# A change to a kernel

A Trainium2 kernel in Tile. Each change is traced through the code before it is run; then its result is given, and at the end why.

## The inputs

From the reference program:

~~~python
D_MODEL = 1024
BATCH = 1
SEQ = 512
DEPTH = 2
N_MIXERS = 2
SB_HEADS = 16
SB_HEAD_DIM = D_MODEL // SB_HEADS
SB_BLOCK = 128
RET_HEADS = 4
RET_QK_DIM = D_MODEL // RET_HEADS
RET_V_DIM = 2 * D_MODEL // RET_HEADS
RET_CHUNK = 128
ROPE_BASE = 10000.0
MLP_HIDDEN = 4 * D_MODEL
RMS_EPS = 1e-6
GN_EPS = 1e-6
N_SB_LAYERS = (DEPTH + N_MIXERS - 1) // N_MIXERS
N_RET_LAYERS = DEPTH // N_MIXERS
kernel_name = "hybrid_stickbreaking_retention_trunk"
F32 = jnp.float32
_drawn_inputs = setup_inputs
def setup_inputs(seed: int = 0) -> dict:
    key = jax.random.key(seed)
    ks = jax.random.split(key, 11)
    def w(k, shape, fan_in):
        return jax.random.normal(k, shape, F32) * (fan_in ** -0.5)
    def gain(k, shape):
        return 1.0 + 0.05 * jax.random.normal(k, shape, F32)
    return {
        "x": jax.random.normal(ks[0], (BATCH, SEQ, D_MODEL), F32),
        "w_sb_in": w(ks[1], (N_SB_LAYERS, D_MODEL, 3 * D_MODEL), D_MODEL),
        "w_sb_out": w(ks[2], (N_SB_LAYERS, D_MODEL, D_MODEL), D_MODEL),
        "w_ret_in": w(ks[3], (N_RET_LAYERS, D_MODEL, 6 * D_MODEL), D_MODEL),
        "w_ret_out": w(ks[4], (N_RET_LAYERS, 2 * D_MODEL, D_MODEL), 2 * D_MODEL),
        "g_mix": gain(ks[5], (DEPTH, D_MODEL)),
        "g_mlp": gain(ks[6], (DEPTH, D_MODEL)),
        "w_mlp_up": w(ks[7], (DEPTH, D_MODEL, MLP_HIDDEN), D_MODEL),
        "w_mlp_down": w(ks[8], (DEPTH, MLP_HIDDEN, D_MODEL), MLP_HIDDEN),
        "g_final": gain(ks[9], (D_MODEL,)),
    }
def setup_inputs(seed=0):
    import zlib
    import numpy as np
    out = dict(_drawn_inputs(seed))
    spreads = {}
    factors = {}
    for name, (base, spread) in spreads.items():
        noise = np.random.default_rng([zlib.crc32(name.encode()), seed]).standard_normal(out[name].shape)
        drawn = base * np.exp(spread * noise) if base else spread * noise
        out[name] = __import__('jax').numpy.asarray(drawn.astype(out[name].dtype))
    for name, factor in factors.items():
        out[name] = (out[name] * factor).astype(out[name].dtype)
    return out
~~~

## The kernel

This version passes the check below.

~~~python
from contextlib import ExitStack
import concourse.bass as bass
import concourse.tile as tile
from concourse import mybir
from concourse._compat import with_exitstack
F32 = mybir.dt.float32
F32R = mybir.dt.float32r
AF = mybir.ActivationFunctionType
ALU = mybir.AluOpType
P = 128
D = 1024
S = 512
KT = D // P
NB = S // P
HD = 64
RET_HEADS = 4
RV = 512
EPS = 1e-6
@with_exitstack
def trunk_kernel(
    ctx: ExitStack,
    tc: tile.TileContext,
    xT: bass.AP,
    w_sb_in: bass.AP,
    w_sb_out: bass.AP,
    w_ret_in: bass.AP,
    w_ret_out: bass.AP,
    w_mlp_up: bass.AP,
    w_mlp_down: bass.AP,
    gains: bass.AP,
    eye: bass.AP,
    rot: bass.AP,
    decay: bass.AP,
    out: bass.AP,
):
    nc = tc.nc
    PSUM = bass.MemoryType.PSUM
    const = ctx.enter_context(tc.tile_pool(name="const", bufs=1))
    hp = ctx.enter_context(tc.tile_pool(name="hp", bufs=1))
    wp = ctx.enter_context(tc.tile_pool(name="wp", bufs=4))
    small = ctx.enter_context(tc.tile_pool(name="small", bufs=2))
    ps = ctx.enter_context(tc.tile_pool(name="ps", bufs=2, space=PSUM))
    def bank(name, tag="t"):
        return ps.tile([P, S], F32, tag=tag, name=name, bufs=4 if tag == "a" else 2)
    set_a, set_b = "aaaa", "zztt"
    last_on_pe = []
    def pe(issued):
        if last_on_pe:
            tc.add_manual_dep(
                issued.ins,
                last_on_pe.pop(),
                mybir.DependencyInfo(mybir.DependencyClass.NoSync, mybir.DependencyReason.DATA),
                reason="order on TensorE",
            )
        last_on_pe.append(issued.ins.name)
    def mm(o, a, b, start, stop, **kw):
        pe(nc.tensor.matmul(o, a, b, start=start, stop=stop, **kw))
    def transpose(o, a):
        pe(nc.tensor.transpose(o, a, ident))
    class Steps:
        def __init__(self, gen):
            self.gen, self.value, self.done = gen, None, False
        def go(self, n):
            for _ in range(n):
                if self.done:
                    return
                try:
                    next(self.gen)
                except StopIteration as end:
                    self.value, self.done = end.value, True
        def end(self):
            while not self.done:
                self.go(1)
            return self.value
    def whole(gen):
        return Steps(gen).end()
    def split_act(src_ap, hi, lo, eng=None):
        nc.scalar.copy(hi, src_ap)
        (eng or nc.vector).tensor_tensor(lo, src_ap, hi.bitcast(F32), op=ALU.subtract)
    def load_w(src, a, b, name, home=None, sub=None):
        pool, bufs = home or (wp, 3)
        raw = wp.tile([P, a, b], F32, tag="raw", name=f"raw_{name}", bufs=3)
        nc.sync.dma_start(raw, src)
        hi = pool.tile([P, a, b], F32R, tag="whi", name=f"whi_{name}", bufs=bufs)
        lo = pool.tile([P, a, b], F32R, tag="wlo", name=f"wlo_{name}", bufs=bufs)
        nc.scalar.copy(hi, raw)
        for j in range(min(a, 2)):
            ks = slice(j * a // 2, (j + 1) * a // 2) if a > 1 else slice(0, 1)
            (sub or nc.vector).tensor_tensor(
                lo[:, ks, :], raw[:, ks, :], hi[:, ks, :].bitcast(F32), op=ALU.subtract
            )
        return hi, lo
    def w_rows(w, k0, n, c0, name, home=None):
        return load_w(
            w[k0 * P : (k0 + n) * P, c0 : c0 + 512].rearrange("(k p) c -> p k c", p=P), n, 512, name, home
        )
    def w_cols(w, k0, c0, name, home=None, sub=None):
        return load_w(
            w[k0 * P : (k0 + 8) * P, c0 : c0 + P].rearrange("(k p) c -> p k c", p=P), 8, P, name, home, sub
        )
    def mm3_steps(o, a_hi, a_lo, b_hi, b_lo, start, stop):
        mm(o, a_hi, b_hi, start, False)
        yield
        mm(o, a_hi, b_lo, False, False)
        yield
        mm(o, a_lo, b_hi, False, stop)
        yield
    def mm3(*args):
        whole(mm3_steps(*args))
    def group_steps(w, c0, kt, act, name, tags, token_major=False, unit=2, home=None):
        banks = [bank(f"{name}_{m}", tags[m]) for m in range(4)]
        for k in range(kt):
            ahi, alo = act[k]
            j = k % unit
            if j == 0:
                whi, wlo = w_rows(w, k, unit, c0, f"{name}_{k}", home)
            for m in range(4):
                ms = slice(m * P, (m + 1) * P)
                flags = (k == 0, k == kt - 1)
                if token_major:
                    yield from mm3_steps(
                        banks[m], ahi[:, ms], alo[:, ms], whi[:, j, :], wlo[:, j, :], *flags
                    )
                else:
                    yield from mm3_steps(banks[m], whi[:, j, ms], wlo[:, j, ms], ahi, alo, *flags)
        return banks
    def group(*args, **kw):
        return whole(group_steps(*args, **kw))
    def chain_steps(w, c0, kt, act, name, tag="a", home=None, sub=None):
        o = bank(name, tag)
        for k in range(kt):
            if k % 8 == 0:
                whi, wlo = w_cols(w, k, c0, f"{name}_{k}", home, sub)
            ahi, alo = act[k]
            yield from mm3_steps(o, whi[:, k % 8, :], wlo[:, k % 8, :], ahi, alo, k == 0, k == kt - 1)
        return o
    def chain(*args):
        return whole(chain_steps(*args))
    ident = const.tile([P, P], F32, name="ident")
    gain = const.tile([P, 5, KT], F32, name="gain")
    ones = const.tile([P, P], F32, name="ones")
    nc.vector.memset(ones, 1.0)
    mhalf = const.tile([P, NB], F32, name="mhalf")
    nc.vector.memset(mhalf, -0.5)
    first = const.tile([P, NB], F32, name="first")
    nc.scalar.activation(first, mhalf, AF.Square)
    h = [hp.tile([P, S], F32, name=f"h{k}") for k in range(KT)]
    x = [
        (hp.tile([P, S], F32R, name=f"xhi{k}"), hp.tile([P, S], F32R, name=f"xlo{k}"))
        for k in range(KT)
    ]
    every = slice(0, S)
    class Norm:
        def __init__(self, name):
            self.name = name
            self.ssum = small.tile([P, S], F32, tag="ssum", name=f"ssum_{name}", bufs=1)
        def add(self, k, ts=every):
            sq = self.ssum
            if k > 0:
                sq = small.tile([P, S], F32, tag="sq", name=f"sq_{self.name}_{k}_{ts.start}")
            nc.scalar.activation(sq[:, ts], h[k][:, ts], AF.Square)
            if k == KT - 1:
                self.last = sq
            elif k > 0:
                nc.vector.tensor_tensor(self.ssum[:, ts], self.ssum[:, ts], sq[:, ts], op=ALU.add)
        def blocks(self, part, ts, start, stop):
            for at in range(ts.start, ts.stop, P):
                col = (at - ts.start) // P
                mm(
                    self.ss[:, col : col + 1], part[:, at : at + P], ones[:, 0:1],
                    start and at == ts.start, stop and at == ts.stop - P,
                )
        def begin(self, ts=every):
            self.ss = bank(f"ss_{self.name}_{ts.start}", "z")
            self.blocks(self.ssum, ts, True, False)
        def end(self, ts=every):
            n = f"{self.name}_{ts.start}"
            nb = (ts.stop - ts.start) // P
            self.blocks(self.last, ts, False, True)
            ss = self.ss
            ms = small.tile([P, NB], F32, tag="ms", name=f"ms_{n}")[:, 0:nb]
            nc.vector.tensor_scalar(ms, ss[:, 0:nb], 1.0 / D, EPS, op0=ALU.mult, op1=ALU.add)
            r = small.tile([P, NB], F32, tag="r", name=f"r_{n}")[:, 0:nb]
            nc.gpsimd.tensor_tensor(r, ms, mhalf[:, 0:nb], op=ALU.pow)
            return r
        def broadcast(self, r, tag="t"):
            diag = small.tile([P, NB, P], F32, tag="diag", name=f"diag_{self.name}", bufs=1)
            for b in range(NB):
                nc.vector.tensor_scalar(diag[:, b, :], ident, r[:, b : b + 1], None, op0=ALU.mult)
            rb_ps = bank(f"rbps_{self.name}", tag)
            mm(rb_ps, ones, diag.rearrange("p b c -> p (b c)"), True, True)
            rb = small.tile([P, S], F32, tag="rb", name=f"rb_{self.name}", bufs=1)
            nc.scalar.copy(rb, rb_ps)
            return rb
    def next_x(k, g, norm):
        gk = gain[:, g, k : k + 1]
        xhi, xlo = x[k]
        nc.scalar.activation(xhi, h[k], AF.Copy, scale=gk)
        nc.vector.scalar_tensor_tensor(
            xlo, h[k], gk, xhi.bitcast(F32), op0=ALU.mult, op1=ALU.subtract
        )
        norm.add(k)
    def residual(k, psum):
        nc.vector.tensor_tensor(h[k], psum, h[k], op=ALU.add)
    def sb_layer(norm0, norm1):
        with ExitStack() as st:
            ap = st.enter_context(tc.tile_pool(name="sb", bufs=2, reuse_waits="tile"))
            w = w_sb_in
            halves = slice(0, HD), slice(HD, P)
            place = {3: (0, 0), 2: (1, 0), 0: (1, 3 * P), 1: (1, 4 * P)}
            wide = (4 * P, 6 * P)
            anew = ap.tile([P, 6 * P], F32, name="anew", bufs=1)
            nc.gpsimd.memset(anew, 0.0)
            for end in (3 * P, 4 * P, 6 * P):
                nc.gpsimd.memset(anew[:, end - 1 : end], 1.0)
            qlo = [[ap.tile([P, S], F32R, name=f"qlo{hh}_{j}", bufs=1) for j in range(1 + hh)] for hh in range(2)]
            for hh in range(2):
                for t in qlo[hh]:
                    nc.gpsimd.memset(t[halves[1 - hh], :].bitcast(F32), 0.0)
            identr = ap.tile([P, P], F32R, name="identr", bufs=1)
            edge_mask = ap.tile([P, 2, P], F32R, name="edge_mask", bufs=1)
            masked = ap.tile([P, 6 * P], F32, tag="sg1", name="masked")[:, 0 : 2 * P]
            nc.gpsimd.memset(masked, 0.0)
            nc.gpsimd.affine_select(
                masked, masked, pattern=[[0, 2], [-1, P]], base=0, channel_multiplier=1,
                compare_op=ALU.is_gt, fill=-1e30,
            )
            nc.gpsimd.tensor_copy(edge_mask.rearrange("p b c -> p (b c)"), masked)
            def v_tiles(half, vb):
                v = []
                for b in range(NB):
                    vt = ap.tile([P, 8, 2, HD], F32R, tag="vo", name=f"v_{half}_{b}", bufs=12)
                    src = vb[b].rearrange("p (h e) -> p h e", e=HD)
                    nc.scalar.activation(vt[:, :, 0, :], src, AF.Copy, scale=r[:, b : b + 1])
                    nc.vector.scalar_tensor_tensor(
                        vt[:, :, 1, :], src, r[:, b : b + 1], vt[:, :, 0, :].bitcast(F32),
                        op0=ALU.mult, op1=ALU.subtract,
                    )
                    v.append(vt)
                return v
            chains = [(f"{'qk'[j]}{p}", j * D + p * P) for p in range(8) for j in range(2)]
            staged, qs, ks = {}, {}, {}
            def fetch(c):
                if c >= len(chains):
                    return
                name, c0 = chains[c]
                raw = wp.tile([P, KT, P], F32, tag="raw", name=f"raw_{name}", bufs=3)
                nc.sync.dma_start(raw, w[0:D, c0 : c0 + P].rearrange("(k p) c -> p k c", p=P))
                staged[c] = name, raw
            def convert(c):
                if c >= len(chains):
                    return
                name, raw = staged[c]
                hi = wp.tile([P, KT, P], F32R, tag="whi", name=f"whi_{name}", bufs=3)
                lo = wp.tile([P, KT, P], F32R, tag="wlo", name=f"wlo_{name}", bufs=3)
                nc.scalar.copy(hi, raw)
                for j in range(2):
                    ks = slice(j * KT // 2, (j + 1) * KT // 2)
                    nc.vector.tensor_tensor(
                        lo[:, ks, :], raw[:, ks, :], hi[:, ks, :].bitcast(F32), op=ALU.subtract
                    )
                staged[c] = hi, lo
            def made(c, o):
                p, is_k = divmod(c, 2)
                hi = ap.tile([P, S], F32R, tag="khi" if is_k else "qhi", name=f"hi{c}", bufs=1)
                lo = ap.tile([P, S], F32R, tag="lo", name=f"lo{c}", bufs=1)
                split_act(o, hi, lo)
                both = []
                for hh, rows in enumerate(halves):
                    t = ap.tile(
                        [P, S], F32R, tag=f"{'qk'[is_k]}{hh}", name=f"{'qk'[is_k]}{p}_{hh}",
                        bufs=2 if hh and not is_k else 1,
                    )
                    nc.sync.dma_start(t[halves[0], :].bitcast(F32), hi[rows, :].bitcast(F32))
                    nc.sync.dma_start(
                        t[halves[1], :].bitcast(F32), (lo if is_k else hi)[rows, :].bitcast(F32)
                    )
                    both.append(t)
                    if not is_k:
                        nc.sync.dma_start(
                            qlo[hh][p % 2 if hh else 0][rows, :].bitcast(F32), lo[rows, :].bitcast(F32)
                        )
                if is_k:
                    ks[p] = both, hi
                else:
                    qs[p] = both
            def qk_steps():
                for c in range(2):
                    fetch(c)
                    convert(c)
                for c in range(len(chains)):
                    o = bank(chains[c][0], "a")
                    fetch(c + 2)
                    whi, wlo = staged.pop(c)
                    for k in range(KT):
                        if k == 4:
                            convert(c + 2)
                        yield from mm3_steps(
                            o, whi[:, k, :], wlo[:, k, :], *x[k], k == 0, k == KT - 1
                        )
                    made(c, o)
            def weights_of(s, late):
                p, hh = divmod(s, 2)
                q, (kk, khi) = qs[p][hh], ks[p]
                ql = qlo[hh][p % 2 if hh else 0]
                keep = [ap.tile([P, wide[j]], F32, tag=f"keep{j}", name=f"keep{j}_{s}") for j in range(2)]
                sg = [ap.tile([P, wide[j]], F32, tag=f"sg{j}", name=f"sg{j}_{s}") for j in range(2)]
                for blocks, tag in (((3,), "z"), ((2, 0), "z"), ((1,), "t" if late else "a")):
                    z = bank(f"z{blocks[0]}_{s}", tag)
                    wd = sum(P * (i + 1) for i in blocks)
                    edge = len(blocks) * P
                    mm(
                        z[:, wd - edge : wd], identr, edge_mask[:, 0 : len(blocks), :], True, False,
                        skip_group_check=True,
                    )
                    at = 0
                    for i in blocks:
                        ts = slice(i * P, (i + 1) * P)
                        cols = slice(0, P * (i + 1))
                        o = z[:, at : at + P * (i + 1)]
                        mm(o, q[:, ts], kk[hh][:, cols], False, False, skip_group_check=True)
                        mm(o, ql[:, ts], khi[:, cols], False, True, skip_group_check=True)
                        at += P * (i + 1)
                    j, at = place[blocks[0]]
                    nc.scalar.activation(keep[j][:, at : at + wd], z[:, 0:wd], AF.Sigmoid, scale=-(HD**-0.5))
                    nc.scalar.activation(sg[j][:, at : at + wd], z[:, 0:wd], AF.Sigmoid, scale=HD**-0.5)
                for j in range(2):
                    rev = keep[j][:, ::-1]
                    if j == 0:
                        nc.vector.tensor_tensor_scan(rev, rev, rev, 1.0, ALU.mult, ALU.bypass)
                    else:
                        nc.vector.tensor_tensor_scan(rev, rev, anew[:, ::-1], 1.0, ALU.mult, ALU.max)
                    nc.vector.tensor_tensor(
                        sg[j][:, 0 : wide[j] - 1], sg[j][:, 0 : wide[j] - 1], keep[j][:, 1 : wide[j]],
                        op=ALU.mult,
                    )
                return {i: sg[j][:, at : at + P * (i + 1)] for i, (j, at) in place.items()}
            def turned(s, a):
                parts = []
                for j, (blocks, tag) in enumerate((((0,), "t"), ((1, 3), "t"), ((2,), "z"))):
                    n = f"{s}_{blocks[0]}"
                    t = bank(f"t{n}", tag)
                    at = 0
                    for b in blocks:
                        for i in range(b, NB):
                            transpose(t[:, at : at + P], a[i][:, b * P : (b + 1) * P])
                            at += P
                    ahi = ap.tile([P, at], F32R, tag=f"ahi{j}", name=f"ahi_{n}", bufs=1)
                    alo = ap.tile([P, at], F32R, tag=f"alo{j}", name=f"alo_{n}", bufs=1)
                    split_act(t[:, 0:at], ahi, alo)
                    at = 0
                    for b in blocks:
                        parts.append((b, ahi[:, at : at + S - b * P], alo[:, at : at + S - b * P]))
                        at += S - b * P
                return parts
            def mixed(s, parts, late):
                av = bank(f"av_{s}", "t" if late else "a")
                for at, (b, *both) in enumerate(parts):
                    vt = v[s // 8][b][:, s % 8, :, :].rearrange("p two e -> p (two e)")
                    for j in range(2):
                        mm(av[:, b * P : S], vt, both[j], at == 0 and j == 0, at == NB - 1 and j == 1)
                return av
            o, pair = [], {}
            def summed(s, av):
                p, hh = divmod(s, 2)
                if hh == 0:
                    pair[p] = ap.tile([P, S], F32, tag="oF", name=f"oF{p}", bufs=1)
                low = ap.tile([HD, S], F32, tag="low", name=f"low_{s}", bufs=1)
                nc.scalar.copy(low, av[HD:P, :])
                nc.vector.tensor_tensor(pair[p][halves[hh], :], av[0:HD, :], low, op=ALU.add)
                if hh:
                    ot = ap.tile([P, 2, S], F32R, tag="vo", name=f"o{p}", bufs=12)
                    split_act(pair[p], ot[:, 0, :], ot[:, 1, :], nc.gpsimd if p < 7 else nc.vector)
                    o.append((ot[:, 0, :], ot[:, 1, :]))
            vb = group(w, 2 * D, KT, first_x, "v0", set_a, token_major=True, unit=1)
            nc.gpsimd.tensor_copy(identr, ident)
            v1 = Steps(group_steps(w, 2 * D + 512, KT, x, "v1", set_b, token_major=True))
            norm0.begin()
            r = norm0.end()
            v = [v_tiles(0, vb), None]
            v1.go(32)
            rb = norm0.broadcast(r, "a")
            vb = v1.end()
            for d in range(KT):
                xr = ap.tile([P, S], F32, tag="sg0", name=f"xr{d}")
                nc.vector.scalar_tensor_tensor(
                    xr, h[d], gain[:, 0, d : d + 1], rb, op0=ALU.mult, op1=ALU.mult
                )
                split_act(xr, *x[d])
            v[1] = v_tiles(1, vb)
            fill = Steps(qk_steps())
            fill.go(3 * 24)
            scored, ready = {}, {}
            for s in range(18):
                late = s > 12
                if s == 13:
                    fill.end()
                    fill = Steps(group_steps(w_sb_out, 0, KT, o, "so0", set_a))
                if s < 16:
                    scored[s] = weights_of(s, late)
                if s > 1:
                    av = mixed(s - 2, ready.pop(s - 2), late)
                fill.go((10, 6, 0)[max(s - 15, 0)])
                if s > 1:
                    summed(s - 2, av)
                if 0 < s < 17:
                    ready[s - 1] = turned(s - 1, scored.pop(s - 1))
                fill.go((14, 6, 0)[max(s - 15, 0)])
            for half in range(2):
                banks = fill.end() if half == 0 else group(w_sb_out, 512, KT, o, "so1", set_b)
                for m in range(4):
                    d = half * 4 + m
                    residual(d, banks[m])
                    next_x(d, 1, norm1)
    def mlp(layer, norm, finish, final=None):
        up, down = w_mlp_up[layer], w_mlp_down[layer]
        with ExitStack() as st:
            mp = st.enter_context(tc.tile_pool(name=f"mlp{layer}", bufs=3, reuse_waits="tile"))
            rb = None
            for half in range(2):
                u2 = []
                for gi in range(4):
                    f0 = half * 2048 + gi * 512
                    steps = Steps(
                        group_steps(up, f0, KT, x, f"up{layer}_{half}_{gi}", (set_a, set_b)[gi % 2])
                    )
                    if rb is None:
                        steps.go(28)
                        norm.begin()
                        r = norm.end()
                        steps.go(24)
                        rb = norm.broadcast(r)
                    banks = steps.end()
                    for m in range(4):
                        n = f"{layer}_{half}_{gi}_{m}"
                        u = mp.tile([P, S], F32, tag="u", name=f"u_{n}")
                        nc.vector.scalar_tensor_tensor(
                            u, banks[m], 0.0, rb, op0=ALU.max, op1=ALU.mult
                        )
                        sq = mp.tile([P, S], F32, tag="usq", name=f"usq_{n}")
                        nc.scalar.activation(sq, u, AF.Square)
                        uhi = mp.tile([P, S], F32R, tag="uhi", name=f"uhi_{n}", bufs=16)
                        ulo = mp.tile([P, S], F32R, tag="ulo", name=f"ulo_{n}", bufs=16)
                        split_act(sq, uhi, ulo)
                        u2.append((uhi, ulo))
                rows = down[half * 2048 : (half + 1) * 2048, :]
                home = mp, 2
                for dg in range(2):
                    name = f"dn{layer}_{half}_{dg}"
                    if half == 0 or dg == 0:
                        banks = group(rows, dg * 512, 16, u2, name, (set_a, set_b)[dg], home=home)
                        for m in range(4):
                            d = dg * 4 + m
                            residual(d, banks[m])
                            if half == 1:
                                finish(d)
                    elif final is None:
                        for d in range(4, 8):
                            residual(d, chain(rows, d * P, 16, u2, f"{name}_{d}", "t", home))
                            finish(d)
                    else:
                        final(rows, u2, name, home)
    def ret_layer(norm0, norm1):
        w = w_ret_in
        with ExitStack() as st:
            rp = st.enter_context(tc.tile_pool(name="ret", bufs=2, reuse_waits="tile"))
            cs = rp.tile([P, 2, S], F32, name="cs", bufs=1)
            nc.scalar.dma_start(cs, rot)
            crs = rp.tile([P, 2, S], F32, name="crs", bufs=1)
            def rotated_steps(c0, name):
                t1 = yield from chain_steps(w, c0, KT, x, f"{name}1", "a")
                t2 = yield from chain_steps(w, c0 + P, KT, x, f"{name}2", "a")
                c, s = crs[:, 0, :], crs[:, 1, :]
                parts = []
                for j, (u1, u2, op) in enumerate(((c, s, ALU.subtract), (s, c, ALU.add))):
                    f1 = rp.tile([P, S], F32, tag="f1", name=f"{name}f1_{j}")
                    f2 = rp.tile([P, S], F32, tag="f2", name=f"{name}f2_{j}")
                    nc.vector.tensor_tensor(f1, t1, u1, op=ALU.mult)
                    nc.vector.tensor_tensor(f2, t2, u2, op=ALU.mult)
                    nc.vector.tensor_tensor(f1, f1, f2, op=op)
                    hi = rp.tile([P, S], F32R, tag=f"{name[0]}hi{j}", name=f"{name}hi{j}", bufs=1)
                    lo = rp.tile([P, S], F32R, tag=f"{name[0]}lo{j}", name=f"{name}lo{j}", bufs=1)
                    split_act(f1, hi, lo)
                    parts.append((hi, lo))
                return parts
            def values(hd, vb):
                v = []
                for b in range(NB):
                    vhi = rp.tile([P, RV], F32R, tag=f"vhi{b}", name=f"vhi{hd}_{b}", bufs=1)
                    vlo = rp.tile([P, RV], F32R, tag=f"vlo{b}", name=f"vlo{hd}_{b}", bufs=1)
                    nc.scalar.activation(vhi, vb[b], AF.Copy, scale=r[:, b : b + 1])
                    nc.vector.scalar_tensor_tensor(
                        vlo, vb[b], r[:, b : b + 1], vhi.bitcast(F32), op0=ALU.mult, op1=ALU.subtract
                    )
                    v.append((vhi, vlo))
                return v
            def scores(hd, q, k, dec):
                out_s = []
                for b in range(NB):
                    wd = S - b * P
                    js = slice(b * P, (b + 1) * P)
                    z = bank(f"rs{hd}_{b}", "a")
                    for j in range(2):
                        mm3(
                            z[:, 0:wd], k[j][0][:, js], k[j][1][:, js],
                            q[j][0][:, b * P : S], q[j][1][:, b * P : S], j == 0, j == 1,
                        )
                    f = rp.tile([P, S], F32, tag="sf", name=f"sf{hd}_{b}")[:, 0:wd]
                    nc.vector.tensor_tensor(f, z[:, 0:wd], dec[:, 0:wd], op=ALU.mult)
                    hi = rp.tile([P, S - b * P], F32R, tag=f"shi{b}", name=f"shi{hd}_{b}", bufs=1)
                    lo = rp.tile([P, S - b * P], F32R, tag=f"slo{b}", name=f"slo{hd}_{b}", bufs=1)
                    split_act(f, hi, lo)
                    out_s.append((hi, lo))
                return out_s
            def mixed(hd, i, sc, v):
                ob = bank(f"ro{hd}_{i}", "a")
                for b in range(i + 1):
                    cols = slice((i - b) * P, (i - b + 1) * P)
                    mm3(ob, sc[b][0][:, cols], sc[b][1][:, cols], v[b][0], v[b][1], b == 0, b == i)
                st6 = small.tile([P, 6], F32, tag="st6", name=f"st6_{hd}_{i}")
                nc.vector.bn_stats(st6, ob)
                mv = small.tile([P, 2], F32, tag="mv", name=f"mv_{hd}_{i}")
                nc.vector.bn_aggr(mv, st6)
                ve = small.tile([P, 1], F32, tag="ve", name=f"ve_{hd}_{i}")
                nc.vector.tensor_scalar(ve, mv[:, 1:2], EPS, None, op0=ALU.add)
                rstd = small.tile([P, 1], F32, tag="rstd", name=f"rstd_{hd}_{i}")
                nc.gpsimd.tensor_tensor(rstd, ve, mhalf[:, 0:1], op=ALU.pow)
                y = rp.tile([P, RV], F32, tag="y", name=f"y{hd}_{i}", bufs=4)
                nc.vector.tensor_scalar(y, ob, mv[:, 0:1], rstd, op0=ALU.subtract, op1=ALU.mult)
                return y
            def gated(hd, i, y, gb):
                gt = rp.tile([P, RV], F32, tag="gate", name=f"gate{hd}_{i}", bufs=2)
                nc.scalar.activation(gt, gb[i], AF.Silu, scale=r[:, i : i + 1])
                nc.vector.tensor_tensor(y, y, gt, op=ALU.mult)
            def turned(hd, i, y, parts, tag):
                yt = bank(f"yt{hd}_{i}", tag)
                for e in range(4):
                    transpose(yt[:, e * P : (e + 1) * P], y[:, e * P : (e + 1) * P])
                ts = slice(i * P, (i + 1) * P)
                split_act(yt.rearrange("p (e t) -> p e t", e=4), parts[0][:, :, ts], parts[1][:, :, ts])
            def out_steps(hd, parts, half):
                act = [(parts[0][:, e, :], parts[1][:, e, :]) for e in range(4)]
                rows = w_ret_out[hd * RV : (hd + 1) * RV, :]
                banks = yield from group_steps(
                    rows, half * 512, 4, act, f"rout{hd}_{half}", (set_a, set_b)[half]
                )
                for m in range(4):
                    d = half * 4 + m
                    residual(d, banks[m])
                    if hd == RET_HEADS - 1:
                        next_x(d, 3, norm1)
            before = ahead = None
            for hd in range(RET_HEADS):
                dec = rp.tile([P, S], F32, tag="dec", name=f"dec{hd}", bufs=1)
                nc.scalar.dma_start(dec, decay[:, hd, :])
                qs = ahead or Steps(rotated_steps(hd * 256, f"q{hd}"))
                ahead = None
                if hd == 0:
                    qs.go(28)
                    norm0.begin()
                    r = norm0.end()
                    qs.go(16)
                    rb = norm0.broadcast(r)
                    for j in range(2):
                        nc.vector.tensor_tensor(crs[:, j, :], cs[:, j, :], rb, op=ALU.mult)
                q = qs.end()
                k = whole(rotated_steps(D + hd * 256, f"k{hd}"))
                v = values(hd, group(w, 2 * D + hd * RV, KT, x, f"rv{hd}", set_b, token_major=True))
                sc = scores(hd, q, k, dec)
                gs = Steps(group_steps(w, 4 * D + hd * RV, KT, x, f"rg{hd}", set_b, token_major=True))
                y = []
                for i in range(NB):
                    gs.go(20)
                    y.append(mixed(hd, i, sc, v))
                gb = gs.end()
                parts = [
                    rp.tile([P, 4, S], F32R, tag=f"y{part}", name=f"y{part}{hd}") for part in ("hi", "lo")
                ]
                fill = [Steps(out_steps(*before, half)) for half in range(2)] if before else []
                for i in range(NB):
                    gated(hd, i, y[i], gb)
                for i in range(NB):
                    if fill:
                        fill[i // 2].go(20)
                    else:
                        ahead = ahead or Steps(rotated_steps((hd + 1) * 256, f"q{hd + 1}"))
                        ahead.go(10)
                    turned(hd, i, y[i], parts, "zt"[i % 2] if i < 2 else "a")
                    if fill and i % 2:
                        fill[i // 2].end()
                before = hd, parts
            for half in range(2):
                whole(out_steps(*before, half))
    norm = Norm("n0")
    warm = bank("warm")
    for _ in range(9):
        mm(warm[:, 0:P], ones, ones, True, True)
    class FirstX:
        def __getitem__(self, k):
            if k == 0:
                nc.scalar.dma_start(gain, gains)
            nc.sync.dma_start(h[k], xT[k * P : (k + 1) * P, :])
            if k == 2:
                nc.sync.dma_start(ident, eye)
            next_x(k, 0, norm)
            return x[k]
    first_x = FirstX()
    nxt = Norm("n1")
    sb_layer(norm, nxt)
    norm, nxt = nxt, Norm("n2")
    mlp(0, norm, lambda d, n=nxt: next_x(d, 2, n))
    norm, nxt = nxt, Norm("n3")
    ret_layer(norm, nxt)
    norm, nxt = nxt, Norm("n4")
    fin = ctx.enter_context(tc.tile_pool(name="fin", bufs=1))
    osb = fin.tile([P, NB, D], F32, name="osb")
    def last(d, ts):
        n = f"{d}_{ts.start}"
        wd = ts.stop - ts.start
        hg = fin.tile([P, S], F32, tag="hg", name=f"hg{n}", bufs=2)[:, 0:wd]
        nc.vector.tensor_scalar(hg, h[d][:, ts], gain[:, 4, d : d + 1], None, op0=ALU.mult)
        tp = bank(f"ft{n}", "a")[:, 0:wd]
        for b in range(wd // P):
            transpose(tp[:, b * P : (b + 1) * P], hg[:, b * P : (b + 1) * P])
        nc.scalar.copy(
            osb[:, ts.start // P : ts.stop // P, d * P : (d + 1) * P],
            tp.rearrange("p (b c) -> p b c", c=P),
        )
    token_halves = slice(0, S // 2), slice(S // 2, S)
    def final(rows, u2, name, home):
        sums = []
        for th, ts in enumerate(token_halves):
            late = [lambda d=d: last(d, every) for d in range(4)] if th == 0 else sums.pop()
            for d in range(4, 8):
                o = bank(f"{name}_{d}_{th}", "t")[:, 0 : S // 2]
                for k in range(16):
                    if k % 8 == 0:
                        whi, wlo = w_cols(rows, k, d * P, f"{name}_{d}_{th}_{k}", home)
                    uhi, ulo = u2[k]
                    mm3(
                        o, whi[:, k % 8, :], wlo[:, k % 8, :], uhi[:, ts], ulo[:, ts], k == 0, k == 15
                    )
                    if k in (9, 15) and late:
                        late.pop(0)()
                    if d == 7 and k == 14:
                        nxt.begin(ts)
                nc.vector.tensor_tensor(h[d][:, ts], o, h[d][:, ts], op=ALU.add)
                nxt.add(d, ts)
                if d < 7:
                    late.append(lambda d=d, ts=ts: last(d, ts))
            def tokens_out(ts=ts):
                r = nxt.end(ts)
                last(7, ts)
                for b in range(ts.start // P, ts.stop // P):
                    for j in range(2):
                        cols = slice(j * 512, (j + 1) * 512)
                        o = osb[:, b, cols]
                        rb = r[:, b - ts.start // P : b - ts.start // P + 1]
                        if j == 0:
                            nc.vector.tensor_scalar(o, o, rb, None, op0=ALU.mult)
                        else:
                            nc.scalar.activation(o, o, AF.Copy, scale=rb)
                        (nc.sync, nc.scalar)[j].dma_start(out[b * P : (b + 1) * P, cols], o)
            late.append(tokens_out)
            sums.append(late)
        for f in sums.pop():
            f()
    mlp(1, norm, nxt.add, final)
def _constants():
    import numpy as np
    f = np.float32
    half = 128
    lin = (np.arange(half, dtype=f) / f(half - 1)).astype(f)
    inv = (f(1.0) / (10000.0 ** lin.astype(np.float64)).astype(f)).astype(f)
    ang = (np.arange(S, dtype=f)[None, :] * inv[:, None]).astype(f).astype(np.float64)
    rot = np.ascontiguousarray(np.stack([np.cos(ang), np.sin(ang)], axis=1).astype(f))
    lg = np.log1p(-np.exp2(-5.0 - np.arange(RET_HEADS)))
    rel = np.arange(S)[None, :] - np.arange(P)[:, None]
    dec = np.where(
        rel[:, None, :] >= 0, np.exp(lg[None, :, None] * np.maximum(rel, 0)[:, None, :]), 0.0
    ) * (256.0**-0.5)
    return np.eye(P, dtype=f), rot, np.ascontiguousarray(dec.astype(f))
def kernel(x, w_sb_in, w_sb_out, w_ret_in, w_ret_out, g_mix, g_mlp, w_mlp_up, w_mlp_down, g_final):
    import numpy as np
    import concourse.bacc as bacc
    from concourse.bass_utils import run_bass_kernel_spmd
    eye, rot, dec = _constants()
    g = np.stack([np.asarray(a) for a in (g_mix[0], g_mlp[0], g_mix[1], g_mlp[1], g_final)])
    arrays = {
        "xT": np.asarray(x)[0].T,
        "w_sb_in": np.asarray(w_sb_in)[0],
        "w_sb_out": np.asarray(w_sb_out)[0],
        "w_ret_in": np.asarray(w_ret_in)[0],
        "w_ret_out": np.asarray(w_ret_out)[0],
        "w_mlp_up": np.asarray(w_mlp_up),
        "w_mlp_down": np.asarray(w_mlp_down),
        "gains": g.reshape(5, KT, P).transpose(2, 0, 1),
        "eye": eye,
        "rot": rot,
        "decay": dec,
    }
    nc = bacc.Bacc("TRN2", target_bir_lowering=False, num_devices=1)
    ins, args = {}, {}
    for name, a in arrays.items():
        a = np.ascontiguousarray(a)
        ins[f"in_{name}"] = a
        args[name] = nc.dram_tensor(
            f"in_{name}", a.shape, mybir.dt.from_np(a.dtype), kind="ExternalInput"
        ).ap()
    args["out"] = nc.dram_tensor("out_0", (S, D), F32, kind="ExternalOutput").ap()
    with tile.TileContext(nc) as tc:
        trunk_kernel(tc, **args)
    res = run_bass_kernel_spmd(nc, [ins], core_ids=[0])
    return res.results[0]["out_0"].reshape(1, S, D)
~~~

## The check

Each version is built for the chip and then run in the instruction-level simulator with its race detector on. The run must end, and the outputs must be finite and agree with the reference within bounds. A version can fail by a data race, a semaphore race, a deadlock, NaN or inf, wrong values, a read of memory that it has not written, or a refusal by the build. The simulator fills memory that was never written with NaN and refuses most reads of bytes that still belong to an earlier tile. Tile gives a tile its slot at its first write; tiles of one tag take their slots in the order in which the code first writes them, while other ready work may be reordered; a deadlock over slots is found when the kernel is built.

## Change 1, to the kernel above

~~~diff
--- before.py
+++ after.py
@@ -28,6 +28,7 @@
     w_mlp_up: bass.AP,
     w_mlp_down: bass.AP,
     gains: bass.AP,
+    g_final: bass.AP,
     eye: bass.AP,
     rot: bass.AP,
     decay: bass.AP,
@@ -137,7 +138,7 @@
     def chain(*args):
         return whole(chain_steps(*args))
     ident = const.tile([P, P], F32, name="ident")
-    gain = const.tile([P, 5, KT], F32, name="gain")
+    gain = const.tile([P, 4, KT], F32, name="gain")
     ones = const.tile([P, P], F32, name="ones")
     nc.vector.memset(ones, 1.0)
     mhalf = const.tile([P, NB], F32, name="mhalf")
@@ -412,7 +413,7 @@
                     d = half * 4 + m
                     residual(d, banks[m])
                     next_x(d, 1, norm1)
-    def mlp(layer, norm, finish, final=None):
+    def mlp(layer, norm, finish):
         up, down = w_mlp_up[layer], w_mlp_down[layer]
         with ExitStack() as st:
             mp = st.enter_context(tc.tile_pool(name=f"mlp{layer}", bufs=3, reuse_waits="tile"))
@@ -454,12 +455,209 @@
                             residual(d, banks[m])
                             if half == 1:
                                 finish(d)
-                    elif final is None:
+                    else:
                         for d in range(4, 8):
                             residual(d, chain(rows, d * P, 16, u2, f"{name}_{d}", "t", home))
                             finish(d)
+    def mlp_s(layer, norm):
+        up, down = w_mlp_up[layer], w_mlp_down[layer]
+        H = 4
+        with ExitStack() as st:
+            mp = st.enter_context(tc.tile_pool(name=f"mlp{layer}", bufs=2, reuse_waits="tile"))
+            hT = mp.tile([P, NB, D], F32, name="hT", bufs=1)
+            rb = None
+            us = {}
+            left, right = slice(0, 512), slice(512, D)
+            low, high = slice(0, S // 2), slice(S // 2, S)
+            def turn(d):
+                t = bank(f"hT{d}", "a")
+                for b in range(NB):
+                    transpose(t[:, b * P : (b + 1) * P], h[d][:, b * P : (b + 1) * P])
+                nc.scalar.copy(hT[:, :, d * P : (d + 1) * P], t.rearrange("p (b c) -> p b c", c=P))
+            def up_steps(g, tags):
+                nonlocal rb
+                steps = Steps(group_steps(up, g * 512, KT, x, f"up{layer}_{g}", tags))
+                n = 0
+                while not steps.done:
+                    steps.go(1)
+                    n += 1
+                    if g == 0 and n == 28:
+                        norm.begin()
+                        r = norm.end()
+                    if g == 0 and n == 52:
+                        rb = norm.broadcast(r)
+                    if g == 1 and n % 12 == 6:
+                        turn(n // 12)
+                    if not steps.done:
+                        yield
+                banks = steps.value
+                U = mp.tile([P, 4, S], F32, tag="U", name=f"U{layer}_{g}", bufs=3)
+                for m in range(4):
+                    u = mp.tile([P, S], F32, tag="u", name=f"u{layer}_{g}_{m}")
+                    nc.vector.scalar_tensor_tensor(u, banks[m], 0.0, rb, op0=ALU.max, op1=ALU.mult)
+                    nc.scalar.activation(U[:, m, :], u, AF.Square)
+                us[g] = U
+            def quarter(c, i, j, tag, bufs):
+                n = f"{layer}_{c}_{i}{j}"
+                t = mp.tile([P, H, 512], F32, tag=tag, name=f"B{n}", bufs=bufs)
+                return t, down[c * 1024 + i * 512 :, :][0:512, j * 512 : (j + 1) * 512].rearrange(
+                    "(k p) c -> p k c", p=P
+                )
+            pairs = slice(0, 2), slice(2, 4)
+            def load(t, src, **kw):
+                for ks in pairs:
+                    nc.gpsimd.dma_start(t[:, ks, :], src[:, ks, :], **kw)
+            class Chunk:
+                def __init__(self, c):
+                    self.c = c
+                    self.forms = {}
+                    self.B, self.at = {}, {}
+                def bring(self, name, tag="B", bufs=2):
+                    i, j = int(name[0]) - 1, int(name[1]) - 1
+                    self.B[name], self.at[name] = quarter(self.c, i, j, tag, bufs)
+                    load(self.B[name], self.at[name])
+                def split(self, t, tag, name, shape):
+                    hi = mp.tile(shape, F32R, tag=f"{tag}hi", name=f"{name}hi", bufs=3)
+                    lo = mp.tile(shape, F32R, tag=f"{tag}lo", name=f"{name}lo", bufs=3)
+                    split_act(t, hi, lo)
+                    return hi, lo
+                def prep(self, i, j):
+                    ks = pairs[j]
+                    n = f"{layer}_{self.c}_{i}_{j}"
+                    U0, U1 = us[2 * self.c], us[2 * self.c + 1] if i else None
+                    v = nc.vector.tensor_tensor
+                    B = self.B
+                    if j == 0:
+                        if i == 0:
+                            self.bring("11", "T", 1)
+                            self.bring("12")
+                        elif i == 1:
+                            self.S = mp.tile([P, H, 256], F32, tag="S", name=f"S{n}", bufs=1)
+                            self.bring("22")
+                    if i == 0:
+                        a, b = U0[:, ks, low], B["11"][:, ks, :]
+                    elif i == 1:
+                        a, b = self.S[:, ks, :], B["11"][:, ks, :]
+                        v(a, U0[:, ks, high], U1[:, ks, high], op=ALU.subtract)
+                        v(b, b, B["12"][:, ks, :], op=ALU.add)
+                    elif i == 2:
+                        a, b = self.S[:, ks, :], B["11"][:, ks, :]
+                        v(a, a, U0[:, ks, low], op=ALU.subtract)
+                        v(b, b, B["22"][:, ks, :], op=ALU.add)
+                    elif i == 3:
+                        a, b = self.S[:, ks, :], B["22"][:, ks, :]
+                        v(a, a, U1[:, ks, low], op=ALU.add)
+                    elif i == 4:
+                        a, b = U0[:, ks, high], B["12"][:, ks, :]
+                        v(a, U0[:, ks, low], a, op=ALU.subtract)
+                    elif i == 5:
+                        a, b = U1[:, ks, low], B["21"][:, ks, :]
                     else:
-                        final(rows, u2, name, home)
+                        a, b = U1[:, ks, high], B["11"][:, ks, :]
+                    self.forms[i, j] = (
+                        self.split(a, "a", f"a{n}", [P, 2, 256]),
+                        self.split(b, "b", f"b{n}", [P, 2, 512]),
+                    )
+                    if j == 1:
+                        if i == 1:
+                            load(B["12"], self.at["22"], accum_op=ALU.add)
+                        elif i == 2:
+                            load(B["11"], down[self.c * 1024 + 512 :, :][0:512, left].rearrange(
+                                "(k p) c -> p k c", p=P
+                            ), accum_op=ALU.add)
+                        elif i == 4:
+                            self.bring("21")
+                def products(self, i, acc, start, turnwise=False):
+                    def one(k, b):
+                        j, at = divmod(k, 2)
+                        (ahi, alo), (bhi, blo) = self.forms[i, j]
+                        ts = slice(b * P, (b + 1) * P)
+                        o, n = acc[b], 0
+                        for p, q in ((ahi, bhi), (ahi, blo), (alo, bhi)):
+                            mm(
+                                o, p[:, at, ts], q[:, at, :], start and k == 0 and n == 0,
+                                k == H - 1 and n == 2, skip_group_check=True,
+                            )
+                            n += 1
+                            yield
+                    if turnwise:
+                        for b in range(2):
+                            for k in range(H):
+                                yield from one(k, b)
+                    else:
+                        for k in range(H):
+                            for b in range(2):
+                                yield from one(k, b)
+            plan = (
+                ("X", 0, left, 1), ("Z", 1, right, 1), ("X", 0, right, -1), ("Z", 0, right, 1),
+                ("X", 1, right, -1), ("Y", 0, left, 1), ("X", 1, left, 1),
+            )
+            CH = 4
+            chunks = [Chunk(c) for c in range(CH)]
+            def add_up(i, acc):
+                _, half, cols, sign = plan[i]
+                for b in range(2):
+                    at = hT[:, 2 * half + b, cols]
+                    nc.vector.tensor_tensor(at, at, acc[b], op=ALU.add if sign > 0 else ALU.subtract)
+            def down_steps(c):
+                ch, banks = chunks[c], {}
+                for i, (name, *_) in enumerate(plan):
+                    start = name not in banks
+                    if start:
+                        tag = "z" if name == "X" else "t"
+                        banks[name] = [bank(f"{name}{layer}_{c}_{b}", tag) for b in range(2)]
+                    run = ch.products(i, banks[name], start, c == CH - 1 and i == 6)
+                    nxt_c, nxt_i = (ch, i + 1) if i < 6 else (chunks[c + 1] if c + 1 < CH else None, 0)
+                    for n, _ in enumerate(run):
+                        if n in (1, 13) and nxt_c:
+                            nxt_c.prep(nxt_i, n // 12)
+                        yield
+                    add_up(i, banks[name])
+                    if c == CH - 1 and i == 5:
+                        out_tokens(0)
+                if c == CH - 1:
+                    out_tokens(2)
+            def out_tokens(b0):
+                for b in range(b0, b0 + 2):
+                    st6 = small.tile([P, 2, 6], F32, tag="st6", name=f"fst6_{b}")
+                    for j, cols in enumerate((right, left)):
+                        nc.vector.bn_stats(st6[:, j, :], hT[:, b, cols])
+                    mv = small.tile([P, 2], F32, tag="mv", name=f"fmv_{b}")
+                    nc.vector.bn_aggr(mv, st6.rearrange("p j s -> p (j s)"))
+                    ms = small.tile([P, 1], F32, tag="ve", name=f"fms_{b}")
+                    nc.vector.tensor_tensor(ms, mv[:, 0:1], mv[:, 0:1], op=ALU.mult)
+                    nc.vector.scalar_tensor_tensor(ms, mv[:, 1:2], EPS, ms, op0=ALU.add, op1=ALU.add)
+                    r = small.tile([P, 1], F32, tag="rstd", name=f"fr_{b}")
+                    nc.gpsimd.tensor_tensor(r, ms, mhalf[:, 0:1], op=ALU.pow)
+                    for j, cols in enumerate((right, left)):
+                        o = hT[:, b, cols]
+                        nc.vector.scalar_tensor_tensor(
+                            o, o, r, gf[0][:, cols], op0=ALU.mult, op1=ALU.mult
+                        )
+                        (nc.sync, nc.scalar)[j].dma_start(out[b * P : (b + 1) * P, cols], o)
+            gf = []
+            whole(up_steps(0, set_a))
+            whole(up_steps(1, set_b))
+            chunks[0].prep(0, 0)
+            chunks[0].prep(0, 1)
+            for c in range(CH):
+                dn = Steps(down_steps(c))
+                if c + 1 < CH:
+                    for g in (2 * c + 2, 2 * c + 3):
+                        ups = Steps(up_steps(g, set_a))
+                        if g == 2:
+                            ups.go(24)
+                        dn.go(12)
+                        for _ in range(12):
+                            ups.go(6 if g == 2 else 8)
+                            dn.go(6)
+                        ups.end()
+                else:
+                    dn.go(4 * 24)
+                    t = mp.tile([P, H, 256], F32, tag="S", name="gf", bufs=1)
+                    nc.sync.dma_start(t, g_final)
+                    gf.append(t.rearrange("p a b -> p (a b)"))
+                dn.end()
     def ret_layer(norm0, norm1):
         w = w_ret_in
         with ExitStack() as st:
@@ -611,61 +809,8 @@
     mlp(0, norm, lambda d, n=nxt: next_x(d, 2, n))
     norm, nxt = nxt, Norm("n3")
     ret_layer(norm, nxt)
-    norm, nxt = nxt, Norm("n4")
-    fin = ctx.enter_context(tc.tile_pool(name="fin", bufs=1))
-    osb = fin.tile([P, NB, D], F32, name="osb")
-    def last(d, ts):
-        n = f"{d}_{ts.start}"
-        wd = ts.stop - ts.start
-        hg = fin.tile([P, S], F32, tag="hg", name=f"hg{n}", bufs=2)[:, 0:wd]
-        nc.vector.tensor_scalar(hg, h[d][:, ts], gain[:, 4, d : d + 1], None, op0=ALU.mult)
-        tp = bank(f"ft{n}", "a")[:, 0:wd]
-        for b in range(wd // P):
-            transpose(tp[:, b * P : (b + 1) * P], hg[:, b * P : (b + 1) * P])
-        nc.scalar.copy(
-            osb[:, ts.start // P : ts.stop // P, d * P : (d + 1) * P],
-            tp.rearrange("p (b c) -> p b c", c=P),
-        )
-    token_halves = slice(0, S // 2), slice(S // 2, S)
-    def final(rows, u2, name, home):
-        sums = []
-        for th, ts in enumerate(token_halves):
-            late = [lambda d=d: last(d, every) for d in range(4)] if th == 0 else sums.pop()
-            for d in range(4, 8):
-                o = bank(f"{name}_{d}_{th}", "t")[:, 0 : S // 2]
-                for k in range(16):
-                    if k % 8 == 0:
-                        whi, wlo = w_cols(rows, k, d * P, f"{name}_{d}_{th}_{k}", home)
-                    uhi, ulo = u2[k]
-                    mm3(
-                        o, whi[:, k % 8, :], wlo[:, k % 8, :], uhi[:, ts], ulo[:, ts], k == 0, k == 15
-                    )
-                    if k in (9, 15) and late:
-                        late.pop(0)()
-                    if d == 7 and k == 14:
-                        nxt.begin(ts)
-                nc.vector.tensor_tensor(h[d][:, ts], o, h[d][:, ts], op=ALU.add)
-                nxt.add(d, ts)
-                if d < 7:
-                    late.append(lambda d=d, ts=ts: last(d, ts))
-            def tokens_out(ts=ts):
-                r = nxt.end(ts)
-                last(7, ts)
-                for b in range(ts.start // P, ts.stop // P):
-                    for j in range(2):
-                        cols = slice(j * 512, (j + 1) * 512)
-                        o = osb[:, b, cols]
-                        rb = r[:, b - ts.start // P : b - ts.start // P + 1]
-                        if j == 0:
-                            nc.vector.tensor_scalar(o, o, rb, None, op0=ALU.mult)
-                        else:
-                            nc.scalar.activation(o, o, AF.Copy, scale=rb)
-                        (nc.sync, nc.scalar)[j].dma_start(out[b * P : (b + 1) * P, cols], o)
-            late.append(tokens_out)
-            sums.append(late)
-        for f in sums.pop():
-            f()
-    mlp(1, norm, nxt.add, final)
+    norm = nxt
+    mlp_s(1, norm)
 def _constants():
     import numpy as np
     f = np.float32
@@ -685,7 +830,7 @@
     import concourse.bacc as bacc
     from concourse.bass_utils import run_bass_kernel_spmd
     eye, rot, dec = _constants()
-    g = np.stack([np.asarray(a) for a in (g_mix[0], g_mlp[0], g_mix[1], g_mlp[1], g_final)])
+    g = np.stack([np.asarray(a) for a in (g_mix[0], g_mlp[0], g_mix[1], g_mlp[1])])
     arrays = {
         "xT": np.asarray(x)[0].T,
         "w_sb_in": np.asarray(w_sb_in)[0],
@@ -694,7 +839,8 @@
         "w_ret_out": np.asarray(w_ret_out)[0],
         "w_mlp_up": np.asarray(w_mlp_up),
         "w_mlp_down": np.asarray(w_mlp_down),
-        "gains": g.reshape(5, KT, P).transpose(2, 0, 1),
+        "gains": g.reshape(4, KT, P).transpose(2, 0, 1),
+        "g_final": np.broadcast_to(np.asarray(g_final), (P, D)).reshape(P, 4, 256),
         "eye": eye,
         "rot": rot,
         "decay": dec,
~~~

### Trace

1. The diff, hunk by hunk.
- `trunk_kernel` gains a DRAM input `g_final`.
- `gain` shrinks from [P,5,KT] to [P,4,KT].
- `mlp` loses its `final` branch.
- New `mlp_s` has pool `mlp1`, tags `hT`, `U`, `u`, `T`, `B`, `S`, `ahi/alo/bhi/blo`, PSUM tags a, z, t, GpSimd DMAs (some with `accum_op`) and the output.
- The old tail (pool `fin`, `Norm("n4")`, `last`, `final`) goes.
- The host packs four gains and a [128,4,256] `g_final`.

2. Gains. `g.reshape(4, KT, P).transpose(2, 0, 1)` gives [128,4,8], matching the tile. Remaining readers use indices 0 (`sb_layer`, `FirstX`), 1, 2 and 3; `gain[:, 4, ...]` went with `last`. In bounds.

3. Is the seven-product algebra right? Let A11=U0 low, A21=U0 high, A12=U1 low, A22=U1 high, and T=A21-A22.
- i0: X=A11·B11.
- i1: Z=T(B11+B12).
- i2: X += (T-A11)(B11+B12+B22).
- i3: Z += (T-A11+A12)B22.
- i4: X += (A11-A21)(B12+B22).
- i5: Y=A12·B21.
- i6: X += A22(B11+B12+B22+B21).

Following `plan`: top right gets -X(i2)+Z(i3) = A11B12+A12B22. Bottom right gets Z(i1)-X(i4) = A21B12+A22B22. Top left gets X(i0)+Y. Bottom left gets X(i6) = A21B11+A22B21. All four are the wanted blocks.

4. Do in-place operands hold the right version? B11 becomes B11+B12 at prep 1 and gains B22 at prep 2; B21 is then added by DMA after `prep(2,1)`. Prep 6 reads it. B12 gains B22 by DMA after `prep(1,1)`, whose DVE reads precede it in code, and prep 4 reads it. U0 high is overwritten only at prep 4, after prep 1 read it; U0 low stays intact. The order holds per pair slice too, because both pairs are read before each accumulate.

5. Accumulating DMAs. The Trainium skill's DMA page allows accumulate only from GpSimd, and warns that nothing holds the bytes between its read and its write. The issuer is `nc.gpsimd.dma_start`, and the two pair slices are disjoint. The bytes of "12" were read by DVE after `bring` landed, and those of "11" were last written by DVE and read by the split. Tile tracks these tiles, so each accumulate waits for earlier accesses and the later split waits for it. Each destination element is named once.

6. Form slots, three per tag. Product 0 holds (0,0),(0,1). At n=1 `prep(1,0)` takes the third slot. At n=13 `prep(1,1)` needs (0,0), read by k=0,1, which is matmuls 1 to 12; the fourteenth has been written by then. A middle trip is identical. The last product is `turnwise`, where (6,0) would live longer, but `nxt_c` is None there. No cycle.

7. B and T slots. Tag B is first written in the order 12, 22, 21, next 12. The "21" follows `prep(4,1)`, the last reader of 12; next 12 comes at i=6, after `prep(3,1)` read 22; next 22 follows `prep(5,1)`. T's next tile comes at i=6 n=1, after `prep(6,1)` at i=5 n=13. S is rewritten per chunk after `prep(3,1)`; `gf` takes it after 96 steps, when that prep (step 61) is past.

8. U, three slots. A chunk is 7×24=168 down steps, run as 84+84 (12+12·6 each). U(2c+2) is written after the first 84, a third slot beside 2c and 2c+1. U(2c+3) needs U(2c), last read at `prep(4,1)`, step index 72+13=85, in the second half: emitted earlier. `chunks[c+1].prep(0,0)` at index 145 finds `us[2c+2]`. In chunk c+1, prep 1 finds `us[2c+3]`, and U(2c+4) takes the slot of U(2c+1), finished at prep 6.

9. PSUM. X takes both z banks and Z both t banks; Y takes the t banks after `add_up(3)`, the last read of Z. Up groups use the four a banks. Does X lose its sum after `stop`? The PSUM page says `last_mm` acts as no flag, and VectorE reads leave the bits. Only the first matmul per bank starts; later products have `start` false with `skip_group_check=True`, so they add. Each b has its own bank, so no start clears another sum. `add_up` has one PSUM input, legal for VectorE.

10. First two up groups. Group 0 uses a, with `ss` on z and the broadcast on t, and no z or t bank held. Group 1 takes zztt after those are read. `turn` fires at n=6,18,...,90, d=0..7, on a banks freed by group 0's `u` operations, which have `rb`. So all of `hT` is written before `add_up` reads it. Group 1's 96 matmuls cover n=90.

11. Space. New pool: hT 16, U 24, u 4, T 8, B 16, S 4, ahi+alo 12, bhi+blo 24: 108 KiB. The replaced set was u 6, usq 6, uhi+ulo 64, whi+wlo 16, plus `fin` 20: 112 KiB. Wider `st6` costs only tens of bytes. Since the fixed pools are otherwise all but unchanged, the peak here falls.

12. Output. Half 0 gets its last add at i=5, then `out_tokens(0)`; half 1 at i=6, then `out_tokens(2)`. `gf` was appended at step 96, before both. `bn_stats` on two runs of 512 plus `bn_aggr` over [P,12] gives mean and variance; var+EPS+mean² is the mean square plus epsilon. Its power -0.5 is taken with `mhalf[:, 0:1]`, on GpSimd in SBUF. All 4×2 blocks of `out` are stored.

13. Matmul legality and precision. Stationary [128,128] and moving [128,512] are F32R, both written by ScalarE copy and VectorE subtract; the output fills one bank. The three hi/lo products keep small errors, and the extra sums only enlarge them by a modest factor.

14. Weighing. No race, cycle, unwritten read or wrong term appeared. The riskiest access is the accumulating DMA into B11 and B12, closed by `load(..., accum_op=ALU.add)` on `nc.gpsimd` after the last reader of the old contents in code. Some doubt remains over builder handling of `accum_op`. The forecast is a pass.

Verdict before the run: it passes the check (chance of passing: 83 in 100).

### Result

The version passed the check. It also gave the right result on a Trainium2 chip.

## Why change 1 passed

A near version deadlocked:

~~~text
DeadlockException: Deadlock detected!
Tile whi_up1_1_0_8194 (needed by I-8196, InstTensorCopy from kernel.py::87) is waiting for a slot of tag 'whi' of pool 'wp' (bufs=3); all of that tag's slots are held by whi_up1_0_2_8062, whi_up1_0_4_8106, whi_up1_0_6_8146.
Tile ss_n3_0_8071 (needed by I-8072, InstMatmult from kernel.py::58) is waiting for a slot of tag 'z' of pool 'ps' (bufs=2); all of that tag's slots are held by up1_0_0_8025, up1_0_1_8026.
Tile B1_0_10_8720 (needed by I-8721, InstDMACopy from kernel.py::509) is waiting for a slot of tag 'B' of pool 'mlp1' (bufs=2); all of that tag's slots are held by B1_0_01_8380, B1_0_11_8404.
[cut]
~~~

From that version to this one:

~~~diff
--- before.py
+++ after.py
@@ -471,9 +471,9 @@
             low, high = slice(0, S // 2), slice(S // 2, S)
             def turn(d):
-                t = bank(f"hT{d}", "zt"[d // 2 % 2])
+                t = bank(f"hT{d}", "a")
                 for b in range(NB):
                     transpose(t[:, b * P : (b + 1) * P], h[d][:, b * P : (b + 1) * P])
                 nc.scalar.copy(hT[:, :, d * P : (d + 1) * P], t.rearrange("p (b c) -> p b c", c=P))
-            def up_steps(g, tags, during=()):
+            def up_steps(g, tags):
                 nonlocal rb
                 steps = Steps(group_steps(up, g * 512, KT, x, f"up{layer}_{g}", tags))
@@ -486,5 +486,5 @@
                         r = norm.end()
                     if g == 0 and n == 52:
-                        rb = norm.broadcast(r, "a")
+                        rb = norm.broadcast(r)
                     if g == 1 and n % 12 == 6:
                         turn(n // 12)
@@ -637,6 +637,6 @@
                         (nc.sync, nc.scalar)[j].dma_start(out[b * P : (b + 1) * P, cols], o)
             gf = []
-            whole(up_steps(0, set_b))
-            whole(up_steps(1, set_a))
+            whole(up_steps(0, set_a))
+            whole(up_steps(1, set_b))
             chunks[0].prep(0, 0)
             chunks[0].prep(0, 1)
@@ -646,7 +646,9 @@
                     for g in (2 * c + 2, 2 * c + 3):
                         ups = Steps(up_steps(g, set_a))
+                        if g == 2:
+                            ups.go(24)
                         dn.go(12)
                         for _ in range(12):
-                            ups.go(8)
+                            ups.go(6 if g == 2 else 8)
                             dn.go(6)
                         ups.end()
~~~

The tight place is the first up group of `mlp_s`, where the norm is finished inside the group. Its four banks are freed only by the `u` operations, which read `rb`. `rb` needs `norm.begin()` at `n == 28`, whose `ss` bank has tag "z", and then `norm.broadcast`, which takes another bank. `whole(up_steps(0, set_a))` leaves both z slots and both t slots free for these, and `rb = norm.broadcast(r)` uses the default tag "t".

The near version ran group 0 with `set_b`, "zztt". The message names the pair: `ss_n3_0_8071` waits for tag 'z', held by `up1_0_0_8025` and `up1_0_1_8026`. Those could be freed only by reads that need `rb`, hence that same `ss`: a cycle.

`pe` chains all TensorE work in code order, so group 0's later matmuls also stop. That likely leaves `whi_up1_0_2_8062` and its two fellows held; the wait on tag 'B' is likely downstream too.

With the sets swapped, `turn` must use "a", because group 1 now holds z and t until its end. The rule is from the code and the message: a bank first written inside a group and needed to release that group cannot share its full tag. The earlier `mlp` was protected by `(set_a, set_b)[gi % 2]` with `gi` 0 for that group.

The trace in hindsight. Step 10 decided it: group 0 on a, `ss` on z, the broadcast on t, the `turn` banks on a freed by group 0. That is the exact place where the near version failed, though step 14 ranked the accumulating DMA as riskiest. The recounts hold: 96 matmuls per up group, 168 down steps per chunk, prep indices 85, 61 and 145, and 108 KiB against 112 KiB. The open doubt about `accum_op` in the builder is settled by the pass, and the right result on the chip covers the accumulates there too. No step rested on left-out lines.

To carry over. When a normalisation is finished inside a matmul group whose evacuation needs its result, check that every PSUM tag it takes (`ss`, the broadcast, and any transpose issued mid-group) has a slot that the open group does not hold.
